# A change to a kernel

A Trainium2 kernel in Tile for eight cores. Each change is traced through the code before it is run; then its result is given, and at the end why.

## The inputs

From the reference program:

~~~python
D_MODEL = 1024
BATCH = 1
SEQ = 512
DEPTH = 1
HEAD_DIM = 64
RWKV_HEADS = 12
RWKV_WIDTH = RWKV_HEADS * HEAD_DIM
DECAY_LORA = 64
ICLR_LORA = 64
GATE_LORA = 128
ATTN_GROUPS = ((128, 1), (512, 4), (2048, 16))
HEADS_PER_GROUP = 4
ATTN_HEADS = HEADS_PER_GROUP * len(ATTN_GROUPS)
ATTN_WIDTH = ATTN_HEADS * HEAD_DIM
ATTN_OUT_WIDTH = HEADS_PER_GROUP * HEAD_DIM
ATTN_BLOCK = 128
ROPE_THETA = 10000.0
D_FF = -(-8 * D_MODEL // (3 * 256)) * 256
SHIFT_WIDTH = 3 * RWKV_WIDTH + DECAY_LORA + ICLR_LORA + GATE_LORA
IN_WIDTH = SHIFT_WIDTH + 3 * ATTN_WIDTH + 2 * D_MODEL
NORM_EPS = 1e-6
GN_EPS = 64e-5
kernel_name = "hybrid_rwkv7_dilated_attn_gated_block"
_drawn_inputs = setup_float32
def setup_float32(seed: int = 0) -> dict:
    key = jax.random.key(0)
    ks = iter(jax.random.split(key, 32))
    f32 = jnp.float32
    nrm = lambda shape, sc: jax.random.normal(next(ks), shape, f32) * sc
    L, D, RW = DEPTH, D_MODEL, RWKV_WIDTH
    return {
        "x": nrm((BATCH, SEQ, D), 1.0),
        "c": nrm((BATCH, D), 1.0),
        "w_ada": nrm((L, D, 6 * D), 0.5 * D ** -0.5),
        "b_ada": nrm((L, 6 * D), 0.02),
        "g_pre_mix": 1.0 + nrm((L, D), 0.05),
        "g_post_mix": 1.0 + nrm((L, D), 0.05),
        "w_in": nrm((L, D, IN_WIDTH), D ** -0.5),
        "mu_shift": jax.random.uniform(next(ks), (L, SHIFT_WIDTH), f32, 0.0, 1.0),
        "w0": jax.random.uniform(next(ks), (L, RW), f32, -5.0, -0.5),
        "w2": nrm((L, DECAY_LORA, RW), 0.1 * DECAY_LORA ** -0.5),
        "a0": nrm((L, RW), 0.5),
        "a2": nrm((L, ICLR_LORA, RW), 0.5 * ICLR_LORA ** -0.5),
        "g2": nrm((L, GATE_LORA, RW), GATE_LORA ** -0.5),
        "k_k": 0.85 + nrm((L, RW), 0.05),
        "k_a": 1.0 + nrm((L, RW), 0.05),
        "r_k": nrm((L, RWKV_HEADS, HEAD_DIM), 0.1),
        "lnx_w": 1.0 + nrm((L, RW), 0.05),
        "lnx_b": nrm((L, RW), 0.02),
        "w_a": nrm((L, RW, D), RW ** -0.5),
        "w_b": nrm((L, ATTN_OUT_WIDTH, D), ATTN_OUT_WIDTH ** -0.5),
        "w_out": nrm((L, D, D), D ** -0.5),
        "g_pre_ffn": 1.0 + nrm((L, D), 0.05),
        "g_post_ffn": 1.0 + nrm((L, D), 0.05),
        "w_ffn_in": nrm((L, D, 2 * D_FF), D ** -0.5),
        "w_ffn_out": nrm((L, D_FF, D), D_FF ** -0.5),
    }
def setup_float32(seed=0):
    import zlib
    import numpy as np
    out = dict(_drawn_inputs(seed))
    spreads = {}
    factors = {'g_post_mix': 3.384,
     'w2': 8.0,
     'k_k': 3.272,
     'k_a': 2.807,
     'lnx_w': 4.983,
     'lnx_b': 8.0,
     'g_pre_ffn': 2.806,
     'g_post_ffn': 4.11}
    for name, (base, spread) in spreads.items():
        noise = np.random.default_rng([zlib.crc32(name.encode()), seed]).standard_normal(out[name].shape)
        drawn = base * np.exp(spread * noise) if base else spread * noise
        out[name] = __import__('jax').numpy.asarray(drawn.astype(out[name].dtype))
    for name, factor in factors.items():
        out[name] = (out[name] * factor).astype(out[name].dtype)
    return out
def setup_inputs():
    return {k: jnp.asarray(v).astype(jnp.bfloat16) for k, v in setup_float32(0).items()}
~~~

## The kernel

This version passes the check below. Parts that the changes do not touch are left out, as marked.

~~~python
import numpy as np
import ml_dtypes
from concourse import mybir
import concourse.bass as bass
import concourse.tile as tile
AF = mybir.ActivationFunctionType
OP = mybir.AluOpType
BF = mybir.dt.bfloat16
F32 = mybir.dt.float32
U16 = mybir.dt.uint16
GROUPS = [list(range(8))]
LN2 = 0.6931471805599453
def input_shard_spec():
    return {}
def _consts():
    p = np.arange(128)[:, None]
    q = np.arange(128)[None, :]
    ident = (p == q).astype(np.float32)
    ones2 = (p // 64 == q // 64).astype(np.float32)
    pair = (p % 64 == q % 64).astype(np.float32)
    i2 = (p % 64 == np.arange(64)[None, :]).astype(np.float32)
    c64 = np.arange(64)[None, :]
    up_s = (c64 > p % 64).astype(np.float32)
    lo_s = (c64 < p % 64).astype(np.float32)
    ones = np.ones((128, 128), np.float32)
    cent = ident - ones2 / 64.0
    ca = np.concatenate([ident, ones2, ones2 / 64.0, pair / 1024.0, i2, up_s, lo_s, ones, cent], 1)
    inv = 10000.0 ** (-np.arange(32, dtype=np.float64) / 32)
    def rope(t):
        ang = t[..., None] * inv
        c, s = np.cos(ang), np.sin(ang)
        return np.concatenate([c, c], -1), np.concatenate([-s, s], -1)
    sa = np.arange(128)
    tk = 4 * sa[:, None] + np.arange(4)[None, :]
    cck, ssk = rope(tk.astype(np.float64))
    m = np.arange(128)
    NEG = -1e30
    m1 = np.where(m[None, :] <= m[:, None], 0.0, NEG)
    m2 = np.where((m[None, :] <= m[:, None]) & ((m[:, None] - m[None, :]) % 4 == 0), 0.0, NEG)
    cb = np.concatenate([cck.reshape(128, 256), ssk.reshape(128, 256), m1, m2], 1)
    co = []
    for par in range(2):
        to = 4 * m[:, None] + 2 * np.arange(2)[None, :] + par
        cco, sso = rope(to.astype(np.float64))
        keys = tk.T.reshape(-1)
        d = to[:, :, None] - keys[None, None, :]
        m0 = np.where((d >= 0) & (d <= 128), 0.0, NEG)
        co.append(np.concatenate([cco.reshape(128, 128), sso.reshape(128, 128), m0.reshape(128, 1024)], 1))
    b = lambda a: np.ascontiguousarray(a).astype(ml_dtypes.bfloat16)
    return b(ca), b(cb), b(np.stack(co))
def kernel(tc, ins, outs, dbg=None):
    nc = tc.nc
    ca_np, cb_np, co_np = _consts()
    ca_d = nc.inline_tensor(ca_np, name="cst_a")
    cb_d = nc.inline_tensor(cb_np, name="cst_b")
    co_d = nc.inline_tensor(co_np, name="cst_o")
    x = ins["x"][0]
    w_in = ins["w_in"][0].rearrange("(k p) n -> p k n", p=128)
    w_ada = ins["w_ada"][0].rearrange("(p k) n -> p k n", p=128)
    pid = nc.sync.partition_id()
    off = (pid // 2) * 192 + (pid % 2) * 64
    par = pid % 2
    jh = (pid // 2) * 64
    parp = nc.gpsimd.partition_id() % 2
    pidt = nc.tensor.partition_id()
    from contextlib import ExitStack
    with ExitStack() as es:
        sb = es.enter_context(tc.sbuf_pool(name="sb", bufs=1))
        ps = es.enter_context(tc.psum_pool(name="ps", bufs=4))
        pa = es.enter_context(tc.psum_pool(name="pa", bufs=4))
        TAGS = dict(h2a0="hTo", fa0="xn", rcv0="xt", rcv1="wao", fa1="wae", h2a1="xn", zg="lnn", part="hT", wf="wr", x1="P", prod="tw",
                    wo0="xt", wo1="xn", w2f="ada2", wb="ada1", h2n="sq", h2T="rn", mT="na", YTr="fk", yl0="yl0", su0="enP", su1="ta", su2="tg",
                    fo="kkn", jkz="jk", jkx="jk", jkf="jk", junk2="junk")
        def T(shape, dt, name, bufs=1):
            tag = TAGS.get(name, name)
            if name[:2] in ("Qn", "Sn"):
                tag, bufs = name[:3], 2
            if name[:3] == "tmp":
                tag, bufs = "tmp", 2
            if tag in ("junk", "jk"):
                bufs = 2
            return sb.tile(shape, dt, name=name, tag=tag, bufs=bufs)
        def PS(name):
            return ps.tile([128, 512], F32, name=name, tag="bank")
        def PA(name):
            return pa.tile([128, 512], F32, name=name, tag="abank")
        act = nc.scalar.activation
        pre0 = nc.scalar.preload_act_table_set("exp_and_others")
        crow = T([128, 8], BF, "crow")
        nc.sync.dma_start(crow[:], ins["c"][0].rearrange("(p k) -> p k", p=128))
        xt = T([128, 4, 1024], BF, "xt")
        xv = x.rearrange("(i p) d -> p i d", p=128)
        ada1 = T([128, 8, 256], BF, "ada1")
        rows = lambda n: ins[n][0].rearrange("(k p) -> k p", p=128)
        ca = T([128, 960], BF, "ca")
        prA = T([56, 128], BF, "prA")
        for i in range(4):
            if i == 1:
                nc.sync.dma_start(ada1[:], w_ada[:, :, bass.ds(pid * 256, 256)])
# ... lines 100 to 108 left out
        def loads2():
# ... lines 110 to 113 left out
            nc.sync.dma_start(prB[3:5, :], mus[2304:2560].rearrange("(k p) -> k p", p=128))
            sl = lambda n: ins[n][0][bass.ds(off, 128)].unsqueeze(0)
            nc.sync.dma_start(prB[5:6, :], sl("w0"))
            nc.sync.dma_start(prB[6:7, :], sl("a0"))
# ... lines 118 to 125 left out
        ident = ca[:, 0:128]
        ones2 = ca[:, 128:256]
        ones64 = ca[:, 256:384]
        pairb = ca[:, 384:512]
# ... lines 130 to 134 left out
        b4 = lambda a: a.unsqueeze(1).broadcast_to([128, 4, 64])
        def ag(o, i, rep=None, rear=None):
            with tc.collective(replica_groups=GROUPS, shared_outs=[o], sems=1) as cc:
                (r,) = cc.sems
                inc = cc.remote_dma_broadcast_einops(o, i, remote_sem=r, repeat=rep, rearrange=rear)
                cc.wait_inc(r, inc, acquire=[o])
# ... lines 141 to 165 left out
        g2 = T([128, 128], BF, "g2")
# ... lines 167 to 202 left out
        WO = []
        def loads3():
            for n in range(2):
                w_ = T([128, 4, 1024], BF, "wo%d" % n)
                WO.append(w_)
                for q in range(2):
                    nc.sync.dma_start(w_[:, 2 * q:2 * q + 2, :], wov[n][:, 2 * q:2 * q + 2, :])
        def loads4():
            w2f = T([128, 3, 1024], BF, "w2f")
            nc.gpsimd.tensor_copy(w2f[:, 0:3, 0:1], YT[:, 0:3].unsqueeze(2))
            nc.sync.dma_start(w2f[:, 0, :], wfo[bass.ds(pid * 352, 128), :])
            nc.sync.dma_start(w2f[:, 1, :], wfo[bass.ds(pid * 352 + 128, 128), :])
            nc.sync.dma_start(w2f[0:96, 2, :], wfo[bass.ds(pid * 352 + 256, 96), :])
            return w2f
# ... lines 217 to 268 left out
        C = lambda r: prU[:, r:r + 1]
# ... lines 270 to 276 left out
        ET = mybir.EngineType
        mid = ExitStack()
        mid.enter_context(tc.manual_schedule(engines={ET.PE, ET.DVE, ET.Activation}))
        ck = lambda i: slice(128 * i, 128 * i + 128)
        HS = [slice(0, 64), slice(64, 128)]
        lo_, hi_ = HS
        c4 = lambda a: a.rearrange("p (c t) -> p c t", t=128)
        c6 = lambda a: a.rearrange("p (c t) -> p c t", t=64)
        mm = nc.tensor.matmul
        ve = nc.vector
        def proj_mm(s, pj=None, ks=range(8)):
            pj = pj or PS("pj")
            for k in ks:
                mm(pj[:], wr[:, k, 128 * s:128 * s + 128], hT[:, k, :], start=k == 0, stop=k == 7)
            return pj
        def proj_ev(s, pj):
            tmp = T([128, 514], BF, "tmp%d" % s)
            nc.gpsimd.memset(tmp[:, 0:1], 0.0)
            act(tmp[:, 1:513], pj[:], AF.Copy, scale=C(s))
            o = T([128, 512], BF, "shf%d" % s)
            ve.scalar_tensor_tensor(o[:], pj[:], omm[:, s:s + 1], tmp[:, 0:512], OP.mult, OP.add)
            return o
# ... lines 299 to 317 left out
        P = T([128, 512], F32, "P")
# ... lines 319 to 339 left out
        WC = T([128, 4], F32, "WC")
# ... lines 341 to 346 left out
        k2 = T([128, 512], BF, "k2")
# ... lines 348 to 352 left out
        AR = T([128, 4, 2, 128], BF, "AR")
        u1 = T([128, 512], BF, "u1")
        ve.tensor_mul(c4(u1[:]), c4(kk0[:]), exP[:, :, 0:128])
        bn = T([128, 512], BF, "bn")
        ve.tensor_mul(bn[:], na[:], rn[:])
        ve.tensor_mul(AR[:, :, 0, :], c4(u1[:]), c4(rn[:]))
        rT = proj_ev(0, pj0)
# ... lines 360 to 368 left out
        S0, N1, OFF = [], [], []
# ... lines 370 to 378 left out
        for jr in range(2):
            nc.gpsimd.tensor_copy(hTo[:, :, jr, :], hv[:, :, jr, :, bass.ds(parp, 1)].rearrange("p k m o -> p k (m o)"))
        QK = [T([128, 448], BF, "qk%d" % jr) for jr in range(2)]
        kv0 = T([128, 4, 128], BF, "kv0")
        gsend = T([128, 4, 256], BF, "gsend")
        POS, PST = {}, {}
        hr = lambda k, i: hT[:, k, :].rearrange("p (m i) -> p i m", i=4)[:, i]
        def own(jr, ks):
            if jr not in POS:
                POS[jr] = PA("po")
            for k in ks:
                mm(POS[jr][:, 0:448], hTo[:, k, jr, :], won[:, k, :], start=k == 0, stop=k == 7)
        def own_ev(jr):
            act(QK[jr][:], POS[jr][:, 0:448], AF.Copy)
            rope_q(jr)
        def kv(i):
            if "kv" not in PST:
                PST["kv"] = PA("pkv")
            for k in range(8):
                mm(PST["kv"][:, ck(i)], hr(k, i), wst[:, k, 0:128], start=k == 0, stop=k == 7)
        def kv_ev():
            act(kv0[:], c4(PST["kv"][:]), AF.Copy)
            rope_k()
        def gate(i, ks=range(8)):
            g_ = i // 2
            if g_ not in PST:
                PST[g_] = PA("pst")
            for k in ks:
                mm(PST[g_][:, 256 * (i % 2):256 * (i % 2) + 256], hr(k, i), wst[:, k, 128:384], start=k == 0, stop=k == 7)
        def gate_ev(g_):
            sl_ = slice(2 * g_, 2 * g_ + 2)
            act(gsend[:, sl_, :], PST[g_][:].rearrange("p (i f) -> p i f", f=256), AF.Tanh, scale=0.5)
            nc.gpsimd.tensor_scalar(gsend[:, sl_, :], gsend[:, sl_, :], 0.5, 0.5, OP.mult, OP.add)
        TOK, PTK = {}, {}
        def tok(n):
            src, rhs = {"Vtk": (lambda i: vT[:, ck(i)], cent), "Atk": (lambda i: AR[:, i, 0, :], ident),
                        "Ktk": (lambda i: ka[:, ck(i)], ident), "Btk": (lambda i: bn[:, ck(i)], ident)}[n]
            pt = PTK[n] = PA("ptk")
            for i in range(4):
                if n == "Vtk":
                    mm(pt[:, ck(i)], src(i), rhs, start=True, stop=True)
                else:
                    nc.tensor.transpose(pt[:].bitcast(BF)[:, ck(i)], src(i), rhs)
        def tok_ev(n):
            o = TOK[n] = T([128, 4, 128], BF, n)
            if n == "Vtk":
                act(o[:], c4(PTK[n][:]), AF.Copy)
            else:
                ve.tensor_copy(o[:], c4(PTK[n][:].bitcast(BF)[:, 0:512]))
        SC, PSC = {}, {}
        def scores(nme):
            lt, a = {"B0": (ka, 0), "B1": (ka, 1), "A1": (bn, 1)}[nme]
            pb_ = PSC[nme] = [PA("psc") for h in range(2)]
            for i in range(4):
                for h in range(2):
                    mm(pb_[h][:, ck(i)], lt[HS[h], ck(i)], AR[HS[h], i, a, :], start=True, stop=True)
        def scores_ev(nme):
            for h in range(2):
                m = T([128, 4, 128], BF, "%s%d" % (nme, h))
                act(m[:], c4(PSC[nme][h][:]), AF.Copy)
                nc.gpsimd.affine_select(m[:], m[:], pattern=[[0, 4], [1, 128]], compare_op=OP.is_gt if nme == "B0" else OP.is_ge, fill=0.0, base=0, channel_multiplier=-1)
                SC[nme, h] = m
        RH = [T([128, 4, 128], BF, "rh%d" % h) for h in range(2)]
        PL = []
        def rhs_(h):
            pl = PA("pl")
            PL.append(pl)
            for i in range(4):
                mm(pl[:, 64 * i:64 * i + 64], SC["B0", h][:, i, :], TOK["Vtk"][:, i, 64 * h:64 * h + 64], start=True, stop=True)
        def rhs_ev():
            for h in range(2):
                act(RH[h][:, :, 0:64], c6(PL[h][:, 0:256]), AF.Copy)
        def rhs_cp():
            for h in range(2):
                nc.gpsimd.tensor_copy(RH[h][:, :, 64:128], TOK["Atk"][:, :, 64 * h:64 * h + 64])
        gt = T([128, 512], BF, "gt")
        bv = T([128, 512], BF, "bv")
        sg = T([128, 512], BF, "sg")
        rkk = T([128, 512], BF, "rkk")
        PB = {}
        def bonus():
            pgr = pg8[:].rearrange("p r t -> p (r t)")
            tmp = T([128, 514], BF, "tmp4")
            nc.gpsimd.memset(tmp[:, 0:1], 0.0)
            ve.tensor_scalar_mul(tmp[:, 1:513], pgr, C(4))
            pg = T([128, 512], BF, "shf4")
            ve.scalar_tensor_tensor(pg[:], pgr, omm[:, 4:5], tmp[:, 0:512], OP.mult, OP.add)
            def nxt():
                tg = T([128, 512], BF, "tg")
                actA(tg[:], pg[:], AF.Tanh, scale=0.5)
                nc.gpsimd.tensor_scalar(sg[:], tg[:], 0.5, 0.5, OP.mult, OP.add)
            return nxt
        def bonus_rkk():
            ve.scalar_tensor_tensor(rkk[:], rT[:], C(9), k2[:], OP.mult, OP.mult)
        def bonus_mm(n):
            PB[n] = PA("pb")
            mm(PB[n][:], ones2 if n == "b" else g2[:], (rkk if n == "b" else sg)[:], start=True, stop=True)
        def bonus_ev():
            ve.tensor_tensor(bv[:], PB["b"][:], vT[:], OP.mult)
            act(gt[:], PB["g"][:], AF.Copy)
            def nxt():
                ve.scalar_tensor_tensor(bv[:], bv[:], C(11), gt[:], OP.add, OP.mult)
            return nxt
        sm2 = T([128, 4], F32, "sm2")
        smb = T([128, 8, 4], F32, "smb")
        PM2 = []
        def mod2(i):
            if i == 0:
                PM2.append(PA("pm2"))
                nc.tensor.transpose(PM2[0][:].bitcast(BF)[:, 128:152], prC[:], ident[0:24, 0:24])
            for k in range(8):
                mm(PM2[0][:, i:i + 1], ada2[:, k, 128 * i:128 * i + 128], cT[:, k:k + 1], start=k == 0, stop=k == 7)
        def mod2_ev():
            ve.tensor_copy(prV[:], PM2[0][:].bitcast(BF)[:, 128:152])
            ve.tensor_copy(sm2[:], PM2[0][:, 0:4])
            ag(smb[:], sm2[:], rep="R p f -> S p R f")
        rowb = []
        vec = T([128, 4, 8], BF, "vec")
        PRW = []
        def rows_v():
            md = T([128, 32], F32, "md")
            ve.tensor_add(md[:], smb[:].rearrange("p r f -> p (r f)"), prT[:, 16:48])
            ve.tensor_mul(vec[:, 0, :], md[:, 0:8], prV[:, 0:8])
            ve.scalar_tensor_tensor(vec[:, 1, :], md[:, 16:24], 1.0, prV[:, 8:16], OP.add, OP.mult)
            ve.tensor_copy(vec[:, 2, :], md[:, 8:16])
            ve.tensor_mul(vec[:, 3, :], md[:, 24:32], prV[:, 16:24])
        def rows_mm(v):
            pr2 = PA("prow")
            PRW.append(pr2)
            for j in range(4):
                for h in range(2):
                    mm(pr2[64 * h:64 * h + 64, ck(j)], vec[:, v, 4 * h + j:4 * h + j + 1].broadcast_to([128, 64]), ident, start=True, stop=True)
        def rows_ev(v):
            rb = T([128, 512], BF, "row%d" % v)
            act(rb[:], PRW[v][:], AF.Copy)
            rowb.append(rb)
        cck = c6(cb[:, 0:256])
        ssk = c6(cb[:, 256:512])
        cco = c6(co[:, 0:128])
        sso = c6(co[:, 128:256])
        k0r = T([128, 4, 64], BF, "k0r")
        k0T = T([64, 4, 128], BF, "k0T")
        V0d = T([128, 4, 2, 64], BF, "V0d")
        OT = T([128, 8, 2, 16], BF, "OT")
        QR, VO, QT, PMS, PTS = {}, {}, {}, {}, {}
        def gate_send():
            Gt = T([128, 8, 128], BF, "Gt")
            with tc.collective(replica_groups=GROUPS, shared_outs=[Gt[:]], sems=1) as cc:
                (r,) = cc.sems
                inc = 0
                for h in range(2):
                    inc += cc.remote_dma_broadcast_einops(Gt[64 * h:64 * h + 64], gsend[:, :, 128 * h:128 * h + 128], remote_sem=r, rearrange="R (S a) i f -> S (a i) R f")
                cc.wait_inc(r, inc, acquire=[Gt[:]])
            return Gt
        def rope_k():
            eng = nc.gpsimd
            k0t = T([128, 4, 64], BF, "k0t")
            eng.tensor_tensor(k0t[:], kv0[:, :, 0:64], cck, OP.mult)
            for hf in range(2):
                eng.tensor_tensor(k0r[:, :, 32 * hf:32 * hf + 32], kv0[:, :, 32 - 32 * hf:64 - 32 * hf], ssk[:, :, 32 * hf:32 * hf + 32], OP.mult)
            eng.tensor_tensor(k0r[:], k0r[:], k0t[:], OP.add)
            for dd in range(2):
                eng.tensor_copy(V0d[:, :, dd, :], kv0[:, :, 64:128])
        def rope_q(jr):
# ... lines 543 to 546 left out
            qt = T([128, 5, 64], BF, "qt%d" % jr)
            bc = lambda a, d: a.unsqueeze(1).broadcast_to([128, 5, d])
            eng.tensor_tensor(qt[:], qv, bc(cco[:, jr, :], 64), OP.mult)
            for hf in range(2):
                eng.tensor_tensor(qr[:, :, 32 * hf:32 * hf + 32], qv[:, :, 32 - 32 * hf:64 - 32 * hf], bc(sso[:, jr, 32 * hf:32 * hf + 32], 32), OP.mult)
            eng.tensor_tensor(qr[:], qr[:], qt[:], OP.add)
            Vo = T([128, 2, 2, 64], BF, "Vo%d" % jr)
            for dd in range(2):
                nc.gpsimd.tensor_copy(Vo[:, :, dd, :], c6(qk[:, 320:448]))
            QR[jr], VO[jr] = qr, Vo
        PAT = {}
        def att_k0():
            pk = PAT["k"] = PA("pk")
            for i in range(4):
                nc.tensor.transpose(pk[:].bitcast(BF)[0:64, ck(i)], k0r[:, i, :], ident)
        def att_k0_ev():
            ve.tensor_copy(k0T[:], c4(PAT["k"][:].bitcast(BF)[0:64, 0:512]))
        def att_q(jr):
            pq_ = PAT["q"] = PA("pqT")
            for hh in range(5):
                nc.tensor.transpose(pq_[:].bitcast(BF)[0:64, ck(hh)], QR[jr][:, hh, :], ident)
        def att_q_ev(jr):
            QT[jr] = T([64, 5, 128], BF, "qT%d" % jr)
            ve.tensor_copy(QT[jr][:], c4(PAT["q"][:].bitcast(BF)[0:64, 0:640]))
        def att_s(jr):
            qT = QT[jr]
            s0 = PAT["s0"] = PA("s0")
            mm(s0[:], qT[:, 0, :], k0T[:].rearrange("p i t -> p (i t)"), start=True, stop=False)
            mm(s0[:], ident, co[:, 256 + 512 * jr:768 + 512 * jr], start=False, stop=True)
            s1 = PAT["s1"] = PA("s1")
            mm(s1[:, 0:256], ident, cb[:, 512:768], start=True, stop=False, skip_group_check=True)
            mm(s1[:, 0:128], qT[:, 1, :], qT[:, 3, :], start=False, stop=False, skip_group_check=True)
            mm(s1[:, 128:256], qT[:, 2, :], qT[:, 4, :], start=False, stop=True, skip_group_check=True)
        def att_s_ev(jr):
            s0, s1 = PAT["s0"], PAT["s1"]
            mx = T([128, 4], F32, "mx%d" % jr)
            ve.reduce_max(mx[:, 0:1], s0[:], axis=mybir.AxisListType.X)
            ve.reduce_max(mx[:, 1:2], s1[:, 0:256], axis=mybir.AxisListType.X)
            ve.tensor_scalar(mx[:, 3:4], mx[:, 0:1], mx[:, 1:2], -0.125, OP.max, OP.mult)
            def nxt():
                Pm = T([128, 768], BF, "Pm%d" % jr)
                sm_ = T([128, 4], F32, "sum%d" % jr)
                act(Pm[:, 0:512], s0[:], AF.Exp, scale=0.125, bias=mx[:, 3:4], accum_out=sm_[:, 0:1])
                act(Pm[:, 512:768], s1[:, 0:256], AF.Exp, scale=0.125, bias=mx[:, 3:4], accum_out=sm_[:, 1:2])
                def nxt2():
                    ve.tensor_add(sm_[:, 2:3], sm_[:, 0:1], sm_[:, 1:2])
                    ve.reciprocal(sm_[:, 3:4], sm_[:, 2:3])
                    nc.gpsimd.tensor_scalar(Pm[:], Pm[:], sm_[:, 3:4], 0.0, OP.mult, OP.add)
                    PMS[jr] = Pm
                return nxt2
            return nxt
        def att_pt(jr):
            pPT = PAT["pt"] = PA("pPT")
            for b_ in range(6):
                nc.tensor.transpose(pPT[:].bitcast(BF)[:, ck(b_)], PMS[jr][:, ck(b_)], ident)
        def att_pt_ev(jr):
            PTS[jr] = T([128, 6, 128], BF, "PT%d" % jr)
            ve.tensor_copy(PTS[jr][:], c4(PAT["pt"][:].bitcast(BF)[:, 0:768]))
        def att_pv(jr):
            pO = PAT["o"] = PA("pO")
            for b_ in range(6):
                mm(pO[:, 0:128], V0d[:, b_] if b_ < 4 else VO[jr][:, b_ - 4], PTS[jr][:, b_, :], start=b_ == 0, stop=b_ == 5)
        def att_pv_ev(jr):
            act(OT[:, :, jr, :], PAT["o"][:, 0:128].rearrange("p (s m) -> p s m", m=16), AF.Copy)
        pend = []
        def L(f, *a):
            return lambda: f(*a)
        def flush():
            todo = list(pend)
            pend.clear()
            for f in todo:
                r = f()
                if callable(r):
                    pend.append(r)
        def step(pe, ev, fpe=(), fev=()):
            pe()
            ev()
            flush()
            for f in fpe:
                f()
            pend.extend(fev)
        gate(0)
        gate(1, range(4))
        pA0 = [PS("pA0") for h in range(2)]
        pN0 = [PA("pN0") for h in range(2)]
        for i in range(4):
            for u in range(2):
                for h in range(2):
                    mm(pA0[h][HS[u], 64 * i:64 * i + 64], bn[HS[h], 128 * i + 64 * u:128 * i + 64 * u + 64], AR[HS[h], i, 0, HS[u]], start=True, stop=True)
        for i in range(4):
            for u in range(2):
                for h in range(2):
                    mm(pN0[h][HS[u], 64 * i:64 * i + 64], AR[HS[h], i, 0, HS[u]], bn[HS[h], 128 * i + 64 * u:128 * i + 64 * u + 64], start=True, stop=True)
        for i in range(4):
            for h in range(2):
                mm(pA0[h][lo_, 256 + 64 * i:320 + 64 * i], bn[HS[h], 128 * i:128 * i + 64], AR[HS[h], i, 0, hi_], start=True, stop=True)
        gate(1, range(4, 8))
        for h in range(2):
            ve.copy_predicated(S0[h][:], b4(mUp), c6(pA0[h][:, 0:256]))
            ve.copy_predicated(N1[h][:], b4(mLo), c6(pN0[h][:, 0:256]))
        def off_ev():
            for h in range(2):
                act(OFF[h][:], c6(pA0[h][lo_, 256:512]), AF.Copy)
        def ar1_ev():
            ve.tensor_mul(AR[:, :, 1, :], c4(rT[:]), exP[:, :, 1:129])
        PRE = {}
        def pre_ln():
            nc.scalar.preload_act_table_set("natural_log_exp_and_others")
        pend.extend([off_ev, L(gate_ev, 0), ar1_ev])
        h4, h8 = range(4), range(4, 8)
        GT = []
        fills = [
            ([L(gate, 2)], []),
            ([L(scores, "B0"), L(tok, "Vtk")], [bonus, L(scores_ev, "B0"), L(tok_ev, "Vtk")]),
            ([L(gate, 3, h4)], [bonus_rkk]),
            ([L(gate, 3, h8)], [L(gate_ev, 1), lambda: GT.append(gate_send())]),
            ([L(tok, "Atk"), L(scores, "A1")], [L(tok_ev, "Atk"), rhs_cp, L(scores_ev, "A1")]),
            ([L(rhs_, 0), L(rhs_, 1), L(kv, 0)], [rhs_ev]),
            ([L(scores, "B1"), L(kv, 1)], [L(scores_ev, "B1")]),
            ([L(kv, 2), L(kv, 3)], [kv_ev]),
            ([L(mod2, 0), L(mod2, 1), L(mod2, 2), L(mod2, 3), L(tok, "Ktk")], [mod2_ev, L(tok_ev, "Ktk"), pre_ln]),
            ([L(tok, "Btk"), L(own, 0, h4)], [L(tok_ev, "Btk")]),
        ]
        cur = list(S0)
        for lev in range(5):
            qn = [T([128, 4, 64], BF, "Qn%d%d" % (h, lev)) for h in range(2)]
            sn = [T([128, 4, 64], BF, "Sn%d%d" % (h, lev)) for h in range(2)]
            pq, px = [], []
            def prod(dst, nme, l_, r_):
                for h in range(2):
                    p_ = PS(nme)
                    dst.append(p_)
                    for i in range(4):
                        for u in range(2):
                            mm(p_[HS[u], 64 * i:64 * i + 64], l_[h][HS[u], i, :], r_[h][HS[u], i, :], start=True, stop=True)
            def evq():
                for h in range(2):
                    act(qn[h][:], c6(pq[h][:, 0:256]), AF.Copy)
            def evx():
                for h in range(2):
                    ve.scalar_tensor_tensor(sn[h][:], cur[h][:], 2.0, c6(px[h][:, 0:256]), OP.mult, OP.add)
            step(lambda: prod(pq, "pq", cur, N1), evq, *fills[2 * lev])
            step(lambda: prod(px, "px", qn, cur), evx, *fills[2 * lev + 1])
            cur = sn
        ZX = [T([128, 4, 128], BF, "zx%d" % h) for h in range(2)]
        RR = [T([128, 4, 128], BF, "rr%d" % h) for h in range(2)]
        WQ = T([128, 3, 128], BF, "WQ")
        Pbd = T([128, 2, 128], BF, "Pbd")
        nc.gpsimd.memset(WQ[:], 0.0)
        nc.gpsimd.memset(Pbd[:], 0.0)
        G = T([128, 3, 128], BF, "G")
        M = {}
        def pe_pz():
            M["z"] = [PS("pz") for h in range(2)]
            for h in range(2):
                for i in range(4):
                    mm(M["z"][h][lo_, ck(i)], cur[h][lo_, i, :], RH[h][lo_, i, :], start=True, stop=True)
        def ev_pz():
            act(ZX[0][lo_], c4(M["z"][0][lo_, :]), AF.Copy)
            ve.tensor_copy(ZX[1][lo_], c4(M["z"][1][lo_, :]))
        def pe_p2():
            M["2"] = [PS("p2") for h in range(2)]
            for h in range(2):
                for i in range(4):
                    mm(M["2"][h][hi_, ck(i)], OFF[h][:, i, :], ZX[h][lo_, i, :], start=True, stop=True)
        def ev_p2():
            for h in range(2):
                ve.tensor_tensor(RR[h][hi_], c4(M["2"][h][hi_, :]), RH[h][hi_], OP.add)
        def pe_p3():
            M["3"] = [PS("p3") for h in range(2)]
            for h in range(2):
                for i in range(4):
                    mm(M["3"][h][hi_, ck(i)], cur[h][hi_, i, :], RR[h][hi_, i, :], start=True, stop=True)
        def ev_p3():
            act(ZX[0][hi_], c4(M["3"][0][hi_, :]), AF.Copy)
            ve.tensor_copy(ZX[1][hi_], c4(M["3"][1][hi_, :]))
        def pe_tr():
            Vtk, Ktk, Btk = TOK["Vtk"], TOK["Ktk"], TOK["Btk"]
            pqw = M["qw"] = PS("pqw")
            pP = M["P"] = PS("pP")
            for h in range(2):
                hs = HS[h]
                for i in range(3):
                    mm(pqw[hs, 64 * i:64 * i + 64], Ktk[:, i, hs], Vtk[:, i, hs], start=True, stop=False)
                    mm(pqw[hs, 64 * i:64 * i + 64], Btk[:, i, hs], ZX[h][:, i, 0:64], start=False, stop=True)
                for i in range(1, 3):
                    mm(pP[hs, 64 * (i - 1):64 * i], ident[hs, hs], i2[hs, :], start=True, stop=False)
                    mm(pP[hs, 64 * (i - 1):64 * i], ZX[h][:, i, 64:128], Btk[:, i, hs], start=False, stop=True)
        def ev_tr():
            for h in range(2):
                hs = HS[h]
                ve.tensor_tensor(WQ[hs, :, hs], c6(M["qw"][hs, 0:192]), WC[hs, 0:3].unsqueeze(2).broadcast_to([64, 3, 64]), OP.mult)
                act(Pbd[hs, :, hs], c6(M["P"][hs, 0:128]), AF.Copy)
        def pe_G():
            pG = M["G"] = PS("pG")
            for i in range(1, 4):
                for h in range(2):
                    mm(pG[HS[h], 128 * (i - 1):128 * i], ZX[h][:, i, 64:128], SC["A1", h][:, i, :], start=True, stop=True)
        def ev_G():
            ve.tensor_tensor(G[:], c4(M["G"][:, 0:384]), AR[:, 1:4, 1, :], OP.add)
        S = [None]
        def pe_S(i):
            if i == 1:
                S.append(WQ[:, 0, :])
            M["S"] = PS("pS")
            mm(M["S"][:, 0:128], Pbd[:, i - 1, :], S[i], start=True, stop=True)
        def ev_S(i):
            s_ = T([128, 128], BF, "St%d" % i)
            ve.scalar_tensor_tensor(s_[:], M["S"][:, 0:128], WC[:, i:i + 1], WQ[:, i, :], OP.mult, OP.add)
            S.append(s_[:])
        YT = T([128, 512], BF, "YT")
        PY = {}
        def pe_y(g, u):
            if g not in PY:
                PY[g] = PS("py")
            py, i = PY[g], 2 * g + u
            o = slice(128 * u, 128 * u + 128)
            for h in range(2):
                hs = HS[h]
                mm(py[hs, o], TOK["Vtk"][:, i, hs], SC["B1", h][:, i, :], start=True, stop=False, skip_group_check=True)
                mm(py[hs, o], ZX[h][:, i, 0:64], SC["A1", h][:, i, :], start=False, stop=i == 0, skip_group_check=True)
            if i > 0:
                mm(py[:, o], S[i], G[:, i - 1, :], start=False, stop=True, skip_group_check=True)
        YW, YQ, YL, YR = [], [], [], []
        def ev_y(g):
            py = PY[g]
            cs_ = slice(256 * g, 256 * g + 256)
            ysq = T([128, 256], BF, "ysq%d" % g)
            act(ysq[:], py[:, 0:256], AF.Square)
            YQ.append(ysq)
            yw = T([128, 256], BF, "yw%d" % g)
            ve.scalar_tensor_tensor(yw[:], py[:, 0:256], C(10), gt[:, cs_], OP.mult, OP.mult)
            YW.append(yw)
        def pe_gn(g):
            M["v", g] = PS("pvr")
            mm(M["v", g][:, 0:256], ones64, YQ[g][:], start=True, stop=True)
        def ev_gn(g):
            cs_ = slice(256 * g, 256 * g + 256)
            yl = T([128, 256], F32, "yl%d" % g)
            act(yl[:], M["v", g][:, 0:256], AF.Ln, bias=cn[:, 9:10])
            rs = T([128, 256], BF, "rs%d" % g)
            act(rs[:], yl[:], AF.Exp, scale=-0.5)
            ve.tensor_mul(YW[g][:], YW[g][:], rs[:])
            ve.tensor_add(YT[:, cs_], YW[g][:], bv[:, cs_])
        def nop():
            pass
        step(pe_pz, ev_pz, [L(own, 0, h8)], [L(own_ev, 0)])
        step(pe_p2, ev_p2, [L(att_k0), L(own, 1, h4)], [att_k0_ev])
        step(pe_p3, ev_p3, [L(own, 1, h8)], [L(own_ev, 1)])
        step(pe_tr, ev_tr, [pe_G, L(bonus_mm, "b"), L(bonus_mm, "g")], [ev_G, bonus_ev])
        step(L(pe_S, 1), L(ev_S, 1), [L(att_q, 0)], [L(att_q_ev, 0)])
        step(L(pe_S, 2), L(ev_S, 2), [L(pe_y, 0, 0), L(att_s, 0)], [L(att_s_ev, 0)])
        step(L(pe_y, 0, 1), L(ev_y, 0))
        step(L(pe_y, 1, 0), nop)
        step(L(pe_y, 1, 1), L(ev_y, 1))
        step(L(pe_gn, 0), L(ev_gn, 0), [L(att_q, 1)], [L(att_q_ev, 1)])
        step(L(pe_gn, 1), L(ev_gn, 1), [], [])
        YTr = T([128, 8, 64], BF, "YTr")
        ag(YTr[:], YT[:].rearrange("p (s t) -> p s t", t=64), rear="R p S f -> S p R f")
        w2f = loads4()
        rows_v()
        step(L(att_s, 1), nop, [L(att_pt, 0)], [L(att_s_ev, 1)])
        step(L(rows_mm, 0), L(att_pt_ev, 0), [L(att_pv, 0)], [])
        step(nop, L(att_pv_ev, 0), [L(rows_mm, 1)], [L(rows_ev, 0)])
        step(nop, nop, [L(rows_mm, 2)], [L(rows_ev, 1)])
        preR = nc.scalar.preload_act_table_set("abs_reciprocal_sqrt_and_small")
        actR = act
        step(L(att_pt, 1), L(att_pt_ev, 1))
        step(L(att_pv, 1), L(att_pv_ev, 1))
        flush()
        OTr = T([128, 8, 32], BF, "OTr")
        ag(OTr[:], OT[:].rearrange("p s j m -> p s (j m)"), rear="R p S f -> S p R f")
        OTn = T([128, 2, 64], BF, "OTn")
        for h in range(2):
            hs = HS[h]
            for pr_ in range(2):
                for jp in range(2):
                    nc.gpsimd.tensor_copy(OTn[hs, jp, :].rearrange("p (m j r) -> p j m r", j=2, r=2)[:, :, :, pr_],
                                          OTr[hs, 2 * (2 * jp + h) + pr_, :].rearrange("p (j m) -> p j m", j=2))
        rows_mm(3)
        rows_ev(2)
        rows_ev(3)
        gmr, gsr, shr, gfr = rowb
        Gt = GT[0]
        mid.close()
        nc.gpsimd.memset(wao[0:64], 0.0)
        pairf = T([128, 128], F32, "pairf")
        nc.gpsimd.tensor_copy(pairf[:], pairb)
        GA2 = T([128, 4, 128], BF, "GA2")
        GB2 = T([128, 4, 128], BF, "GB2")
        for n in range(2):
            nc.gpsimd.tensor_copy(GA2[64 * n:64 * n + 64], Gt[0:64, 4 * n:4 * n + 4, :])
            nc.gpsimd.tensor_copy(GB2[64 * n:64 * n + 64], Gt[64:128, 4 * n:4 * n + 4, :])
        GA2 = GA2[:].rearrange("p r f -> p (r f)")
        GB2 = GB2[:].rearrange("p r f -> p (r f)")
        cc2 = lambda c_: slice(256 * c_, 256 * c_ + 256)
        es.enter_context(tc.manual_schedule(engines={ET.PE, ET.DVE, ET.Activation}))
        def warm(rhs, n):
            pw_ = PA("warm")
            for q in range(n):
                nc.tensor.matmul(pw_[:], ident, rhs, start=True, stop=True)
        mga = T([128, 512], BF, "prb")
        mg = T([128, 512], BF, "mg")
        mT = T([128, 4, 128], BF, "mT")
        pYa = [PS("pYa0"), PS("pYa1")]
        for c_ in range(2):
            for sl_ in range(8):
                w = (wae if sl_ % 2 == 0 else wao)[:, sl_ // 2]
                for n in range(2):
                    o = 512 * n + 256 * c_
                    nc.tensor.matmul(pYa[c_][64 * n:64 * n + 64, 0:256], YTr[:, sl_, :], w[:, o:o + 256], start=sl_ == 0, stop=sl_ == 7)
            nc.vector.tensor_tensor(mga[:, cc2(c_)], pYa[c_][:, 0:256], GA2[:, cc2(c_)], OP.mult)
        pYb = [PS("pYb0"), PS("pYb1")]
        for c_ in range(2):
            for j in range(2):
# ... lines 862 to 866 left out
        for c_ in range(2):
            pmt = PA("pmt")
            pmb = pmt[:].bitcast(BF)
            for jj in range(2):
                nc.tensor.transpose(pmb[:, ck(jj)], mg[:, ck(2 * c_ + jj)], ident)
            act(mT[:, 2 * c_:2 * c_ + 2, :], pmb[:, 0:256].rearrange("p (k t) -> p k t", t=128), AF.Copy)
        pZ = [PS("pZ0"), PS("pZ1")]
        for j in range(4):
            for n in range(2):
# ... lines 876 to 880 left out
        def rms_sq(src, st, tag):
            for c_ in range(2):
                jk = T([128, 256], BF, "jk" + tag)
                act(jk[:], src(c_), AF.Square, accum_out=st[:, c_:c_ + 1])
        def rms_rstd(st, tag, f):
            pst_ = PA("pst" + tag)
            for c_ in range(2):
                nc.tensor.matmul(pst_[:, 0:1], pairf[:], st[:, c_:c_ + 1], start=c_ == 0, stop=c_ == 1)
            return f(st[:, 3:4], pst_[:, 0:1], AF.Abs_reciprocal_sqrt, bias=cn[:, 10:11])
# ... lines 890 to 921 left out
        MS = (128, 128, 96)
        PU = [PS("pu%d" % mt) for mt in range(3)]
        PG = [PA("pgf%d" % mt) for mt in range(3)]
        for c_ in range(2):
            for mt in range(3):
                M = MS[mt]
# ... lines 928 to 931 left out
        for mt in range(3):
            M = MS[mt]
# ... lines 934 to 939 left out
        def actF(*a, **k):
            with tc.issue_after(preF.ins):
                return act(*a, **k)
# ... lines 943 to 945 left out
        PFS = {}
        def pf_mm(g, mts):
            c_, h, i = g
            if g not in PFS:
                PFS[g] = (PS if i % 2 == 0 else PA)("pf")
            for mt in mts:
                M = MS[mt]
                lt = fT[0:M, mt, :].rearrange("p (m i) -> p i m", i=4)[:, i]
                o = 512 * h + 256 * c_
                nc.tensor.matmul(PFS[g][:, 0:256], lt, w2f[0:M, mt, o:o + 256], start=mt == 0, stop=mt == 2)
# ... lines 956 to 996 left out
~~~

## The check

Each version is built for the chip and then run in the instruction-level simulator with its race detector on. The run must end, and the outputs must be finite and agree with the reference within bounds. A version can fail by a data race, a semaphore race, a deadlock, NaN or inf, wrong values, a read of memory that it has not written, or a refusal by the build. The simulator fills memory that was never written with NaN and refuses most reads of bytes that still belong to an earlier tile. Tile gives a tile its slot at its first write; tiles of one tag take their slots in the order in which the code first writes them, while other ready work may be reordered; a deadlock over slots is found when the kernel is built.

## Change 1, to the kernel above

~~~diff
--- before.py
+++ after.py
@@ -66,8 +66,14 @@
     from contextlib import ExitStack
     with ExitStack() as es:
         sb = es.enter_context(tc.sbuf_pool(name="sb", bufs=1))
-        ps = es.enter_context(tc.psum_pool(name="ps", bufs=4))
         pa = es.enter_context(tc.psum_pool(name="pa", bufs=4))
+        psx = [tc.psum_pool(name="ps0", bufs=4)]
+        ps = [psx[0].__enter__()]
+        def swap_ps(name, bufs):
+            if psx[0] is not None:
+                psx[0].__exit__(None, None, None)
+            psx[0] = tc.psum_pool(name=name, bufs=bufs)
+            ps[0] = psx[0].__enter__()
         TAGS = dict(h2a0="hTo", fa0="xn", rcv0="xt", rcv1="wao", fa1="wae", h2a1="xn", zg="lnn", part="hT", wf="wr", x1="P", prod="tw",
                     wo0="xt", wo1="xn", w2f="ada2", wb="ada1", h2n="sq", h2T="rn", mT="na", YTr="fk", yl0="yl0", su0="enP", su1="ta", su2="tg",
                     fo="kkn", jkz="jk", jkx="jk", jkf="jk", junk2="junk")
@@ -81,7 +87,9 @@
                 bufs = 2
             return sb.tile(shape, dt, name=name, tag=tag, bufs=bufs)
         def PS(name):
-            return ps.tile([128, 512], F32, name=name, tag="bank")
+            return ps[0].tile([128, 512], F32, name=name, tag="bank")
+        def PW(name):
+            return ps[0].tile([128, 2, 512], F32, name=name, tag="wide")
         def PA(name):
             return pa.tile([128, 512], F32, name=name, tag="abank")
         act = nc.scalar.activation
@@ -435,7 +443,10 @@
         def scores_ev(nme):
             for h in range(2):
                 m = T([128, 4, 128], BF, "%s%d" % (nme, h))
-                act(m[:], c4(PSC[nme][h][:]), AF.Copy)
+                if h == 0:
+                    act(m[:], c4(PSC[nme][h][:]), AF.Copy)
+                else:
+                    ve.tensor_copy(m[:], c4(PSC[nme][h][:]))
                 nc.gpsimd.affine_select(m[:], m[:], pattern=[[0, 4], [1, 128]], compare_op=OP.is_gt if nme == "B0" else OP.is_ge, fill=0.0, base=0, channel_multiplier=-1)
                 SC[nme, h] = m
         RH = [T([128, 4, 128], BF, "rh%d" % h) for h in range(2)]
@@ -455,6 +466,8 @@
         bv = T([128, 512], BF, "bv")
         sg = T([128, 512], BF, "sg")
         rkk = T([128, 512], BF, "rkk")
+        ones2r = T([128, 128], BF, "ones2r")
+        nc.gpsimd.tensor_scalar(ones2r[:], ones2, C(9), 0.0, OP.mult, OP.add)
         PB = {}
         def bonus():
             pgr = pg8[:].rearrange("p r t -> p (r t)")
@@ -469,10 +482,10 @@
                 nc.gpsimd.tensor_scalar(sg[:], tg[:], 0.5, 0.5, OP.mult, OP.add)
             return nxt
         def bonus_rkk():
-            ve.scalar_tensor_tensor(rkk[:], rT[:], C(9), k2[:], OP.mult, OP.mult)
+            nc.gpsimd.tensor_tensor(rkk[:], rT[:], k2[:], OP.mult)
         def bonus_mm(n):
             PB[n] = PA("pb")
-            mm(PB[n][:], ones2 if n == "b" else g2[:], (rkk if n == "b" else sg)[:], start=True, stop=True)
+            mm(PB[n][:], ones2r[:] if n == "b" else g2[:], (rkk if n == "b" else sg)[:], start=True, stop=True)
         def bonus_ev():
             ve.tensor_tensor(bv[:], PB["b"][:], vT[:], OP.mult)
             act(gt[:], PB["g"][:], AF.Copy)
@@ -591,7 +604,10 @@
                 def nxt2():
                     ve.tensor_add(sm_[:, 2:3], sm_[:, 0:1], sm_[:, 1:2])
                     ve.reciprocal(sm_[:, 3:4], sm_[:, 2:3])
-                    nc.gpsimd.tensor_scalar(Pm[:], Pm[:], sm_[:, 3:4], 0.0, OP.mult, OP.add)
+                    if jr == 0:
+                        nc.gpsimd.tensor_scalar(Pm[:], Pm[:], sm_[:, 3:4], 0.0, OP.mult, OP.add)
+                    else:
+                        ve.tensor_scalar_mul(Pm[:], Pm[:], sm_[:, 3:4])
                     PMS[jr] = Pm
                 return nxt2
             return nxt
@@ -639,14 +655,14 @@
                     mm(pN0[h][HS[u], 64 * i:64 * i + 64], AR[HS[h], i, 0, HS[u]], bn[HS[h], 128 * i + 64 * u:128 * i + 64 * u + 64], start=True, stop=True)
         for i in range(4):
             for h in range(2):
-                mm(pA0[h][lo_, 256 + 64 * i:320 + 64 * i], bn[HS[h], 128 * i:128 * i + 64], AR[HS[h], i, 0, hi_], start=True, stop=True)
+                mm(pN0[h][lo_, 256 + 64 * i:320 + 64 * i], bn[HS[h], 128 * i:128 * i + 64], AR[HS[h], i, 0, hi_], start=True, stop=True)
         gate(1, range(4, 8))
         for h in range(2):
             ve.copy_predicated(S0[h][:], b4(mUp), c6(pA0[h][:, 0:256]))
             ve.copy_predicated(N1[h][:], b4(mLo), c6(pN0[h][:, 0:256]))
         def off_ev():
             for h in range(2):
-                act(OFF[h][:], c6(pA0[h][lo_, 256:512]), AF.Copy)
+                act(OFF[h][:], c6(pN0[h][lo_, 256:512]), AF.Copy)
         def ar1_ev():
             ve.tensor_mul(AR[:, :, 1, :], c4(rT[:]), exP[:, :, 1:129])
         PRE = {}
@@ -657,37 +673,39 @@
         GT = []
         fills = [
             ([L(gate, 2)], []),
-            ([L(scores, "B0"), L(tok, "Vtk")], [bonus, L(scores_ev, "B0"), L(tok_ev, "Vtk")]),
-            ([L(gate, 3, h4)], [bonus_rkk]),
-            ([L(gate, 3, h8)], [L(gate_ev, 1), lambda: GT.append(gate_send())]),
-            ([L(tok, "Atk"), L(scores, "A1")], [L(tok_ev, "Atk"), rhs_cp, L(scores_ev, "A1")]),
+            ([L(scores, "B0"), L(tok, "Vtk")], [L(scores_ev, "B0"), L(L, tok_ev, "Vtk"), bonus_rkk]),
+            ([L(gate, 3)], [L(gate_ev, 1), bonus]),
+            ([L(tok, "Atk"), L(scores, "A1")], [L(tok_ev, "Atk"), rhs_cp, L(scores_ev, "A1"), lambda: GT.append(gate_send())]),
             ([L(rhs_, 0), L(rhs_, 1), L(kv, 0)], [rhs_ev]),
             ([L(scores, "B1"), L(kv, 1)], [L(scores_ev, "B1")]),
             ([L(kv, 2), L(kv, 3)], [kv_ev]),
-            ([L(mod2, 0), L(mod2, 1), L(mod2, 2), L(mod2, 3), L(tok, "Ktk")], [mod2_ev, L(tok_ev, "Ktk"), pre_ln]),
-            ([L(tok, "Btk"), L(own, 0, h4)], [L(tok_ev, "Btk")]),
+            ([L(own, 0, h4), L(tok, "Ktk")], [L(tok_ev, "Ktk")]),
+            ([L(own, 0, h8)], [L(own_ev, 0)]),
+            ([L(tok, "Btk"), L(mod2, 0), L(mod2, 1), L(mod2, 2), L(mod2, 3)], [L(tok_ev, "Btk"), mod2_ev]),
         ]
+        swap_ps("ps1", 2)
         cur = list(S0)
+        w2_ = lambda a: a[:].rearrange("p (b i) t -> p b (i t)", b=2)
         for lev in range(5):
             qn = [T([128, 4, 64], BF, "Qn%d%d" % (h, lev)) for h in range(2)]
             sn = [T([128, 4, 64], BF, "Sn%d%d" % (h, lev)) for h in range(2)]
             pq, px = [], []
             def prod(dst, nme, l_, r_):
                 for h in range(2):
-                    p_ = PS(nme)
+                    p_ = PW(nme)
                     dst.append(p_)
-                    for i in range(4):
-                        for u in range(2):
-                            mm(p_[HS[u], 64 * i:64 * i + 64], l_[h][HS[u], i, :], r_[h][HS[u], i, :], start=True, stop=True)
+                    for i, u in ((0, 0), (2, 1), (1, 0), (3, 1), (2, 0), (0, 1), (3, 0), (1, 1)):
+                        mm(p_[HS[u], i // 2, 64 * (i % 2):64 * (i % 2) + 64], l_[h][HS[u], i, :], r_[h][HS[u], i, :], start=True, stop=True)
             def evq():
                 for h in range(2):
-                    act(qn[h][:], c6(pq[h][:, 0:256]), AF.Copy)
+                    act(w2_(qn[h]), pq[h][:, :, 0:128], AF.Copy)
             def evx():
                 for h in range(2):
-                    ve.scalar_tensor_tensor(sn[h][:], cur[h][:], 2.0, c6(px[h][:, 0:256]), OP.mult, OP.add)
+                    ve.scalar_tensor_tensor(w2_(sn[h]), w2_(cur[h]), 2.0, px[h][:, :, 0:128], OP.mult, OP.add)
             step(lambda: prod(pq, "pq", cur, N1), evq, *fills[2 * lev])
             step(lambda: prod(px, "px", qn, cur), evx, *fills[2 * lev + 1])
             cur = sn
+        swap_ps("ps2", 4)
         ZX = [T([128, 4, 128], BF, "zx%d" % h) for h in range(2)]
         RR = [T([128, 4, 128], BF, "rr%d" % h) for h in range(2)]
         WQ = T([128, 3, 128], BF, "WQ")
@@ -790,30 +808,28 @@
             ve.tensor_add(YT[:, cs_], YW[g][:], bv[:, cs_])
         def nop():
             pass
-        step(pe_pz, ev_pz, [L(own, 0, h8)], [L(own_ev, 0)])
-        step(pe_p2, ev_p2, [L(att_k0), L(own, 1, h4)], [att_k0_ev])
-        step(pe_p3, ev_p3, [L(own, 1, h8)], [L(own_ev, 1)])
-        step(pe_tr, ev_tr, [pe_G, L(bonus_mm, "b"), L(bonus_mm, "g")], [ev_G, bonus_ev])
-        step(L(pe_S, 1), L(ev_S, 1), [L(att_q, 0)], [L(att_q_ev, 0)])
-        step(L(pe_S, 2), L(ev_S, 2), [L(pe_y, 0, 0), L(att_s, 0)], [L(att_s_ev, 0)])
-        step(L(pe_y, 0, 1), L(ev_y, 0))
-        step(L(pe_y, 1, 0), nop)
-        step(L(pe_y, 1, 1), L(ev_y, 1))
-        step(L(pe_gn, 0), L(ev_gn, 0), [L(att_q, 1)], [L(att_q_ev, 1)])
-        step(L(pe_gn, 1), L(ev_gn, 1), [], [])
+        step(pe_pz, ev_pz, [L(att_k0), L(own, 1, h4)], [att_k0_ev])
+        step(pe_p2, ev_p2, [L(own, 1, h8)], [L(own_ev, 1)])
+        step(pe_p3, ev_p3, [L(bonus_mm, "b"), L(bonus_mm, "g")], [bonus_ev, L(L, pre_ln)])
+        step(pe_tr, ev_tr, [pe_G, L(att_q, 0)], [L(att_q_ev, 0)])
+        step(L(pe_S, 1), lambda: (ev_S(1), ev_G()), [L(pe_y, 0, 0)], [])
+        step(L(pe_S, 2), L(ev_S, 2), [L(pe_y, 0, 1), L(pe_y, 1, 0), L(att_s, 0)], [])
+        step(L(pe_y, 1, 1), lambda: (ev_y(0), ev_y(1)), [], [])
+        step(lambda: (pe_gn(0), pe_gn(1)), lambda: (ev_gn(0), ev_gn(1)), [L(att_q, 1)], [L(att_q_ev, 1), L(att_s_ev, 0)])
         YTr = T([128, 8, 64], BF, "YTr")
         ag(YTr[:], YT[:].rearrange("p (s t) -> p s t", t=64), rear="R p S f -> S p R f")
         w2f = loads4()
         rows_v()
-        step(L(att_s, 1), nop, [L(att_pt, 0)], [L(att_s_ev, 1)])
-        step(L(rows_mm, 0), L(att_pt_ev, 0), [L(att_pv, 0)], [])
-        step(nop, L(att_pv_ev, 0), [L(rows_mm, 1)], [L(rows_ev, 0)])
-        step(nop, nop, [L(rows_mm, 2)], [L(rows_ev, 1)])
-        preR = nc.scalar.preload_act_table_set("abs_reciprocal_sqrt_and_small")
-        actR = act
+        flush()
+        step(L(att_s, 1), nop, [], [L(att_s_ev, 1)])
+        step(nop, nop, [L(rows_mm, 0)], [L(rows_ev, 0)])
+        step(L(att_pt, 0), L(att_pt_ev, 0), [L(att_pv, 0)], [L(att_pv_ev, 0)])
+        step(L(rows_mm, 1), nop, [L(rows_mm, 2)], [L(rows_ev, 1)])
         step(L(att_pt, 1), L(att_pt_ev, 1))
         step(L(att_pv, 1), L(att_pv_ev, 1))
         flush()
+        preR = nc.scalar.preload_act_table_set("abs_reciprocal_sqrt_and_small")
+        actR = act
         OTr = T([128, 8, 32], BF, "OTr")
         ag(OTr[:], OT[:].rearrange("p s j m -> p s (j m)"), rear="R p S f -> S p R f")
         OTn = T([128, 2, 64], BF, "OTn")
@@ -828,6 +844,7 @@
         rows_ev(3)
         gmr, gsr, shr, gfr = rowb
         Gt = GT[0]
+        es.callback(lambda: psx[0].__exit__(None, None, None))
         mid.close()
         nc.gpsimd.memset(wao[0:64], 0.0)
         pairf = T([128, 128], F32, "pairf")
~~~

### Trace

1. Hunks in order.
   - The `ps` pool becomes `ps0`/`ps1`/`ps2`, exchanged by `swap_ps`, and `PW` gives `[128, 2, 512]` F32 tiles (tag `wide`).
   - `scores_ev` h=1 copies on DVE.
   - `ones2r` (256 B) is added, `bonus_rkk` moves to GpSimd, and `bonus_mm("b")` uses `ones2r`.
   - `nxt2` for jr=1 scales `Pm` on DVE.
   - The OFF product moves to `pN0[h][lo_, 256:512]`.
   - `fills` is reordered, and the level loop uses two-bank tiles.
   - The tail steps are reordered, `pre_ln` and `preR` move, and an exit callback closes the last pool.

2. Bank count. `pa` holds 4 banks. `ps0` holds 4, `ps1` holds 2 × 4 KiB = 4 banks, and `ps2` holds 4. Each stage totals 8 banks, or 16 KiB per partition, which is what the Trainium skill gives for PSUM. `pa` is entered first, so the exchanged pool is always the last one opened. At the end `es` unwinds the second schedule, then the callback, then `pa`.

3. Is a `ps0` tile read after the first swap? Pending at that point is `[off_ev, L(gate_ev, 0), ar1_ev]`. `off_ev` now reads `pN0`, a `PA` tile; `gate_ev` reads `PST[0]`, also `PA`; `ar1_ev` reads SBUF. `pA0` is last read by `ve.copy_predicated(S0[h][:], ...)`, before the swap. `bonus` reads `pg8`, whose allocation is left out; its `"p r t"` shape does not come from the printed `PS`. At the second swap the last `px` pair has been read by `evx`.

4. OFF inside `pN0`. N1 products fill columns 0–255 on both halves, and OFF fills 256–511 on partitions 0–63. Every matmul has `start=True, stop=True`, so a cleared written-bit costs no partial sum. All matmuls into `pN0[h]` take rows `HS[h]`, so one bank sees one row tile. DVE and ACT both read the bank; they belong to one tile, which Tile serializes per bank.

5. Level product, run by hand. The pairs are (0,0),(2,1),(1,0),(3,1),(2,0),(0,1),(3,0),(1,1): all eight (i,u) once. i=0 goes to bank 0 columns 0–63, i=1 to bank 0 columns 64–127, i=2 to bank 1 columns 0–63, i=3 to bank 1 columns 64–127. `w2_` maps `(b i)` with b=2, so block i = 2b + i%2 agrees. The read `[:, :, 0:128]` covers exactly the written bytes. u=0 and u=1 can share a bank, but in different partition halves, and the skill's PSUM page reports different quadrants of a bank as clean. Each matmul output of 64 columns stays in one bank. In `evx` only `px` is in PSUM, so the single-PSUM-input rule holds.

6. `wide` slots. Two `pq` tiles take both slots. `px` waits for `evq`, which depends on earlier `pq` matmuls; the next level's `pq` waits for `evx`. No cycle arises on levels 0, 2 or 4.

7. Can four `abank` slots deadlock through the deferred readers? Fill tiles are read at the next step's flush, after that step's `ev`.
   - Step 0: flush frees `pN0` and `PST[0]`; gate 2 holds 1.
   - Step 1: B0 ×2 and Vtk make 4.
   - Step 2: flush frees B0 and defers Vtk; gate 3 reuses `PST[1]`; 2 live.
   - Step 3: flush runs `tok_ev("Vtk")` and `gate_ev(1)`; Atk and A1 ×2 make 3.
   - Step 4: those are freed; PL ×2 and kv make 3.
   - Step 5: PL is freed; kv and B1 ×2 make 3.
   - Steps 6–9: kv is freed in step 7; own plus Ktk is 2; Btk plus `pm2` is 2.
   
   The loop never needs a fifth.

8. Deferred closures. `L(L, tok_ev, "Vtk")` returns a lambda at the step 2 flush, which re-queues it; it runs in step 3. `rhs_` in step 4 then finds `TOK["Vtk"]` and `SC["B0", h]`. `rhs_cp` follows `tok_ev("Atk")`. `bonus` runs in step 3 and its `tg` closure in step 4, long before `bonus_mm`. `gate_send` runs at the step 4 flush, after both `gate_ev` calls have written `gsend`.

9. Tail, names and order.
   - `k0r` comes from `kv_ev` in step 7, before `att_k0`.
   - `own_ev(0)` runs in step 9, before `att_q(0)`. `rope_q` is partly left out; the printed end sets `QR` and `VO`.
   - `ev_G` is emitted with `ev_S(1)`, before `pe_y(0, 1)` reads `G[:, 0]`.
   - `pe_S(2)` reads `S[2]` from `ev_S(1)`, and `pe_y(1, 1)` reads `S[3]` from `ev_S(2)`.
   
   The `bank` tiles pz, p2, p3, pqw/pP, pG, pS, py, pvr each reuse slots whose readers were emitted in an earlier step.

10. Tail `abank` peak. `att_s(0)` holds s0 and s1 across the collective; `att_q(1)` makes 3. The extra `flush()` runs `att_q_ev(1)` and the maxima of jr=0. `att_s(1)` then makes exactly 4. Is jr=0 lost when `PAT["s0"]` is overwritten? `s0, s1 = PAT["s0"], PAT["s1"]` was already captured by `nxt`. The exponentials free two, and `rows_mm(0)` makes 3. `att_pt(0)` makes 4 and finds `PMS[0]`; its reader is the immediate `ev`, which needs nothing later. `nxt` of jr=1 then frees its scores before `att_pv(0)`. `PMS[1]` is set in the following step, before `att_pt(1)`.

11. Activation sets. The last printed Tanh before `pre_ln` is in step 4; `pre_ln` is delivered at the S1 flush, ahead of `ev_gn`'s Ln and Exp and both attention Exps. `preR` follows the last Exp. ACT is under the manual schedule, so those places hold.

12. Arithmetic and engines. `ones2r[p, q]` is `ones2[p, q] * C(9)[p]`, and the matmul sums over p, giving the same sum with one rounding moved. `rT`, `k2` and `ones2` are SBUF tiles, and `C(9)` reads `prU`, whose allocation is left out; an existing GpSimd `tensor_scalar` takes a column pointer the same way. The jr=1 DVE scaling is exactly in place, not a shifted overlap. `scores_ev` reads one PSUM input. Space grows by 256 B, small, and the total cannot be formed.

13. Weighing. No fault is established. The riskiest new accesses are the `off_ev` read after `ps0` is closed, answered by `act(OFF[h][:], c6(pN0[h][lo_, 256:512]), AF.Copy)` on a `pa` tile, and the four-deep `att_s(1)`, answered by the extra `flush()`. Residual doubt lies in the builder's treatment of pools swapped inside a manual schedule and in omitted lines. The forecast is a pass.

Verdict before the run: it passes the check (chance of passing: 80 in 100).

### Result

The version passed the check.

## Why change 1 passed

A near version deadlocked:

~~~text
concourse.bass_interp.DeadlockException: Deadlock detected!
Core 0, ins I-547, BassTilePoolBoundary (release boundary of pool ps0) from kernel.py::74 deadlocked waiting for instruction I-575, InstActivation from kernel.py::665 to complete in instruction I-547
Core 0, ins I-547, BassTilePoolBoundary (release boundary of pool ps0) from kernel.py::74 deadlocked waiting for instruction I-576, InstActivation from kernel.py::665 to complete in instruction I-547
Core 0, ins I-548, BassTilePoolBoundary (alloc boundary of pool ps1) from kernel.py::76 deadlocked waiting for instruction I-547, BassTilePoolBoundary (release boundary of pool ps0) from kernel.py::74 to complete in instruction I-548
[cut]
~~~

From that version to this one:

~~~diff
--- before.py
+++ after.py
@@ -656,5 +656,5 @@
         for i in range(4):
             for h in range(2):
-                mm(pA0[h][lo_, 256 + 64 * i:320 + 64 * i], bn[HS[h], 128 * i:128 * i + 64], AR[HS[h], i, 0, hi_], start=True, stop=True)
+                mm(pN0[h][lo_, 256 + 64 * i:320 + 64 * i], bn[HS[h], 128 * i:128 * i + 64], AR[HS[h], i, 0, hi_], start=True, stop=True)
         gate(1, range(4, 8))
         for h in range(2):
@@ -663,5 +663,5 @@
         def off_ev():
             for h in range(2):
-                act(OFF[h][:], c6(pA0[h][lo_, 256:512]), AF.Copy)
+                act(OFF[h][:], c6(pN0[h][lo_, 256:512]), AF.Copy)
         def ar1_ev():
             ve.tensor_mul(AR[:, :, 1, :], c4(rT[:]), exP[:, :, 1:129])
~~~

The likeliest place to break was the first pool exchange: `off_ev` is queued before `swap_ps("ps1", 2)` but is issued at the first `flush()`, after it.

In `step`, `ev()` precedes `flush()`, so Activation gets `evq` first and the OFF copies behind it. `evq` reads `pq`, a `PW` tile of `ps1`, and `ps1` opens only once `ps0` is released.

The passing line `act(OFF[h][:], c6(pN0[h][lo_, 256:512]), AF.Copy)` reads a `PA` tile. Nothing on that queue then holds `ps0`: the last reads of `pA0` are the `ve.copy_predicated(S0[h][:], ...)` calls, issued before the swap.

The near version read `pA0` there. Its message shows I-548, the alloc boundary of `ps1`, waiting for I-547, the release boundary of `ps0`, which waits for Activations I-575 and I-576. Their line falls on the `act(OFF[h][:]...)` of the differing hunk. The cut message does not print the remaining link, but in code order `evq` stands ahead of them on Activation and needs a `pq` that cannot be written.

The deciding rule, from the message and the code: a pool's release waits for every reader of its tiles.

The trace in hindsight. Step 3 decided it: it traced the pending list and found that `off_ev` "now reads `pN0`". It treated a late read as the danger and did not draw the cycle through `evq` on the Activation queue, which the near run shows.

The bank counts of steps 7 and 10 recount correctly, each with a peak of 4.

Step 5 leans on clean quadrants that the PSUM page measured for two different engines. For two TensorE row tiles that page quotes that they cannot access one bank at the same time, so the chip question stays open (not run).

Steps 3, 9 and 12 touch left-out lines (`pg8`, `rope_q`, `prU`). The pass settles, in the simulator, the doubt about swapped pools.

To carry over. When a change closes one PSUM pool and opens another inside a manual schedule, list every deferred read of the old pool's tiles. Check that none is issued on an engine behind work that needs the new pool.
